# A change to a kernel

A Trainium2 kernel in raw Bass. Each change is traced through the code before it is run; then its result is given, and at the end why.

## The inputs

From the reference program:

~~~python
D_MODEL = 1024
BATCH = 1
SEQ = 256
DEPTH = 2
N_A = DEPTH // 2
N_B = DEPTH - N_A
HEAD_DIM = 64
N_MIX_HEADS = 12
N_KV_GROUPS = 2
HEADS_PER_GROUP = N_MIX_HEADS // N_KV_GROUPS
N_MEM_HEADS = 4
N_MEM = 256
L_CMP = 32
CMP_STRIDE = 16
CMP_HIDDEN = 256
L_SEL = 64
TOP_N = 16
WINDOW = 512
Q_BLOCK = 128
D_FF = 2816
CONV_WIDTH = 3
ROPE_THETA = 10000.0
EPS = 1e-6
NEG = -1e30
FORCE_BONUS = 1e4
MIX_W = N_MIX_HEADS * HEAD_DIM
MEM_W = N_MEM_HEADS * HEAD_DIM
BRANCH_KV_W = 6 * N_KV_GROUPS * HEAD_DIM
GATE_W = 3 * N_MIX_HEADS
A_IN = MIX_W + BRANCH_KV_W + GATE_W + MEM_W
B_IN = MIX_W + MEM_W
SHARED_W = 2 * MIX_W + N_MIX_HEADS
GRID_W = 64
CTX_LEN = 256
N_MIXERS = 3
NORM_EPS = 1e-6
N_MOD = 6
MLA_HEADS = 8
MLA_Q_LORA = 512
MLA_KV_LORA = 256
MLA_NOPE = 128
MLA_ROPE = 64
MLA_V = 128
CONV_DIM = D_MODEL
GQA_HEADS = 16
GQA_KV_HEADS = 8
GQA_HEAD_DIM = 128
MOE_GROUPS = 4
MOE_EXPERTS_PER_GROUP = 8
MOE_EXPERTS = MOE_GROUPS * MOE_EXPERTS_PER_GROUP
MOE_TOP_K = 2
MOE_FF = 512
def setup_inputs(seed=0):
    out = dict(first_inputs(seed))
    for name, value in second_inputs(seed + 1).items():
        if name != "x":
            out[name + "_2"] = value
    return out
def setup_inputs(seed=0):
    import zlib
    import numpy as np
    out = dict(_drawn_inputs(seed))
    spreads = {}
    factors = {'attn_norm': 3.7,
     'mem_norm': 8.0,
     'conv_b': 3.093,
     'a_gate_b': 8.0,
     'a_cmp_b1': 8.0,
     'a_cmp_b2': 4.691,
     'kv_norm': 3.705,
     'b_fgate': 32.208,
     'mla_g_q_2': 8.0,
     'mla_g_kv_2': 4.776,
     'moe_b_group_2': 20.368,
     'moe_b_expert_2': 10.257,
     'norm_ffn_g_2': 3.324}
    for name, (base, spread) in spreads.items():
        noise = np.random.default_rng([zlib.crc32(name.encode()), seed]).standard_normal(out[name].shape)
        drawn = base * np.exp(spread * noise) if base else spread * noise
        out[name] = __import__('jax').numpy.asarray(drawn.astype(out[name].dtype))
    for name, factor in factors.items():
        out[name] = (out[name] * factor).astype(out[name].dtype)
    return out
~~~

## The kernel

This version passes the check below. Parts that the changes do not touch are left out, as marked.

~~~python
from contextlib import ExitStack
import numpy as np
import concourse.bass as bass
from concourse import mybir
D = 1024
S = 256
L_CTX = 256
P = 128
KT = D // P
TC = S // P
EPS = 1e-6
DEPTH = 2
HD = 64
NH = 12
# ... lines 15 to 24 left out
L_CMP, CMP_STRIDE, CMP_HID = 32, 16, 256
N_CMP = (S - L_CMP) // CMP_STRIDE + 1
# ... lines 27 to 35 left out
SCALE_M = (NOPE + ROPE) ** -0.5
GRID_W = 64
# ... lines 38 to 51 stand in the diff
    plan += [("mem0", CH)]
    plan += [("cmp", CH)] * 4
# ... lines 54 to 56 left out
    plan += [("mem1", CH)]
    plan += [("wo1", CH)] * 2
# ... lines 59 to 75 stand in the diff
    c["ident"] = np.eye(P, dtype=f)
    c["ones"] = np.ones((P, P), f)
# ... lines 78 to 87 left out
    end = (np.arange(N_CMP) * CMP_STRIDE + L_CMP - 1)
# ... lines 89 to 96 left out
    pos = np.stack([np.arange(S) // GRID_W, np.arange(S) % GRID_W], 1).astype(f)
    ang = pos[:, :, None] * inv
# ... lines 99 to 104 stand in the diff
        sel[h, h, :] = 1.0
    c["sel"] = sel.reshape(P, -1)
    return c
CONST_W = {"ident": P, "ones": P, "before": P, "causal": 2 * P, "axial": 128, "iota": P, "tokid": 4}
SMALL_W = {"gcols": KT * 7, "modg": KT * 4, "g_q": QL // P, "g_kv": KVL // P, "ccol": KT * 2, "conv3": KT * TAPS,
           "b_fgate": NH}
def two_blocks(nc, dram, out_x):
    fp32, bf16, i32 = mybir.dt.float32, mybir.dt.bfloat16, mybir.dt.int32
    ALU = mybir.AluOpType
    ACT = mybir.ActivationFunctionType
    AX = mybir.AxisListType
    ctx = ExitStack()
    with ctx:
        def sb(name, shape, dt=fp32):
            return ctx.enter_context(nc.sbuf_tensor(name, shape, dt))
        ring = sb("ring", [P, RING, CH])
# ... lines 121 to 123 left out
        WORK = 18944
        work = sb("work", [P, WORK])
        const = {n: sb("c_" + n, [P, w]) for n, w in CONST_W.items()}
        small = {n: sb("s_" + n, [P, w]) for n, w in SMALL_W.items()}
        mod = sb("mod", [P, DEPTH, N_MOD * KT, 2])
# ... lines 129 to 141 stand in the diff
            v = work[0:parts, lo:lo + n]
            names = "abcd"[:len(shape)]
            if len(shape) == 1:
                return v
            return v.rearrange(f"p ({' '.join(names)}) -> p {' '.join(names)}", **dict(zip(names, shape)))
# ... lines 147 to 154 left out
        class Span:
            def __init__(self, sem, base, n):
                self.sem, self.base, self.n = sem, base, n
                self.end = base + n
            def at(self, k):
                return k + self.base
        slot_full = [ctx.enter_context(nc.semaphore(f"slot_full{i}")) for i in range(RING)]
        chunk_used = ctx.enter_context(nc.semaphore("chunk_used"))
# ... lines 163 to 168 left out
        dve_step = ctx.enter_context(nc.semaphore("dve_step"))
# ... lines 170 to 186 left out
        def Stage(**counts):
            return {n: K[n].span(k) for n, k in counts.items()}
# ... lines 189 to 193 left out
        XH = 16896
# ... lines 195 to 198 left out
        prod = area(XH, 2, BW)
# ... lines 200 to 254 left out
        cbuf = area(8192, 2, 2, S)
        cu = area(9216, 2, S + 2)
# ... lines 257 to 269 stand in the diff
        g4 = {n: area(RB + 784 + 16 * i, 4, G) for i, n in enumerate(("a", "e", "p", "b", "eq", "oh"))}
        e8 = {n: area(RB + 880 + 32 * i, 4, EPG) for i, n in enumerate(
# ... lines 272 to 274 left out
        dst_f = area(RB + 1224, 2, 4)
        q_f = area(RB + 1232, 2, 4)
        b_f = area(RB + 1240, 2, 4)
        q_i = work[:, RB + 1248:RB + 1256].bitcast(i32).rearrange("p (a b) -> p a b", a=2)
        b_i = work[:, RB + 1256:RB + 1264].bitcast(i32).rearrange("p (a b) -> p a b", a=2)
# ... lines 280 to 292 stand in the diff
        def sel_row(h):
            return selr[0:NH, h // 2, (h % 2) * P:(h % 2 + 1) * P]
# ... lines 295 to 351 left out
        st = {}
        def norm_stage(name, T, width=D):
# ... lines 354 to 361 left out
        def ffn_stage(name):
            st[name] = Stage(aux_loaded=16, up_ready=FT, up_copied=FT, conv_step=4 * FT, conv_a=FT, conv_b=FT,
                             silu_done=FT, gated=FT, banks_ready=1, dve_evac=1)
# ... lines 365 to 376 stand in the diff
            st["comb" + tag] = Stage(y_fetched0=32 * (T // 2), y_fetched1=32 * (T // 2), combined=T)
        st["mod"] = Stage(banks_ready=1, dve_evac=1, route_act=1)
# ... lines 379 to 440 left out
            def at(i):
                w, c = i // T, i % T
                return t[:, c, lo[w]:lo[w] + widths[w]], ps[:, i % BANKS, 0:widths[w]], 1.0
# ... lines 444 to 477 left out
        @block.sync
        def _(sp):
# ... lines 480 to 489 stand in the diff
                if whole and n0 < RING:
                    for u in range(RING):
                        load(n0 + u)
                    n0, count, whole = n0 + RING, count - RING, whole - 1
                if whole:
                    with sp.Fori(0, whole) as i:
# ... lines 496 to 502 stand in the diff
            def loads(*names):
                for name in names:
                    n0, count = first_of(name), count_of(name)
                    if count > 2 * RING:
                        load_run(n0, count)
# ... lines 508 to 544 stand in the diff
                sp.dma_start(out_x[c * P:(c + 1) * P, :], x_res[:, c, :]).then_inc(stored, 16)
            sp.wait_ge(stored, 16 * TC)
        @block.tensor
        def _(pe):
            owed = [0]
            def mm(out, lhsT, rhs, start, stop, done=None):
                ins = nc.tensor.matmul(out, lhsT, rhs, start=start, stop=stop)
                if done is not None:
                    ins.then_inc(done, 1)
                elif owed[0]:
                    ins.then_inc(chunk_used, 1)
                    owed[0] = 0
            def tr(out, rows, done=None):
                k = rows.shape[0]
                ins = nc.tensor.transpose(out, rows, const["ident"][0:k, 0:k])
                if done is not None:
                    ins.then_inc(done, 1)
                elif owed[0]:
                    ins.then_inc(chunk_used, 1)
                    owed[0] = 0
            nxt = [0]
# ... lines 566 to 572 stand in the diff
                owed[0] = 1
            def bank_free(s, i, n=BANKS):
# ... lines 575 to 578 left out
            def norm(name, T, width=D):
                s = st[name]
                per = max(1, width // BW)
                kk = min(4, width // P)
# ... lines 583 to 658 left out
            def ffn(name):
                s = st[name]
                n0 = nxt[0]
                nxt[0] += FT
                def up(t, slot, w8, first):
                    pe.wait_ge(slot_full[slot % RING], w8)
                    if not first:
                        pe.wait_ge(s["up_copied"].sem, s["up_copied"].at(t - 1))
                    w = ring[:, slot % RING, 0:KT * 256].rearrange("p (k n) -> p k n", k=KT)
                    return w
                def products(w, par, rel):
                    for f in range(2):
                        for k in range(KT):
                            ins = nc.tensor.matmul(ps[:, par, f * S:(f + 1) * S], w[:, k, f * P:(f + 1) * P],
                                                   hT[:, k, 0:S], start=k == 0, stop=k == KT - 1)
                            if rel and f == 0 and k == 0:
                                ins.then_inc(chunk_used, 1)
                            if f == 1 and k == KT - 1:
                                ins.then_inc(s["up_ready"].sem, 1)
                def down(t, slot, par, start, stop):
                    pe.wait_ge(s["gated"].sem, s["gated"].at(t + 1))
                    w = ring[:, slot % RING, KT * 256:KT * 256 + D]
                    for c in range(TC):
                        for h in range(2):
# ... lines 683 to 703 stand in the diff
            def gate_rows(name, streams):
                s = st[name]
# ... lines 706 to 718 left out
            def route(name, T):
                s = st[name]
                E0, E1, M = (t32[n].rearrange("p t g e -> p t (g e)") for n in ("E0", "E1", "M"))
                pe.wait_ge(s["aux_loaded"].sem, s["aux_loaded"].end)
                for c in range(T):
                    for k in range(KT):
                        mm(ps[:, 0, c * (G + E):(c + 1) * (G + E)], hT[:, k, c * P:(c + 1) * P], wr[:, k, :],
                           k == 0, k == KT - 1, s["route_pe"].sem if c == T - 1 and k == KT - 1 else None)
                pe.wait_ge(s["route_dve"].sem, s["route_dve"].at(3))
# ... lines 728 to 730 left out
                           q == 0, q == c)
                for c in range(T):
# ... lines 733 to 754 stand in the diff
                        if h == 0 and not first:
                            pe.wait_ge(s["xT_done"].sem, s["xT_done"].at(b * 2))
                        for k in range(4):
# ... lines 758 to 826 stand in the diff
            n_mod = count_of("mod")
            ccols = small["ccol"][:].rearrange("p (k s) -> p k s", s=2)
# ... lines 829 to 835 left out
            with pe.Fori(1, n_mod // RING) as i:
                for u in range(RING):
                    pe.wait_ge(slot_full[u], i * 16 + 16)
# ... lines 839 to 865 left out
            for kind in range(2):
                for half in range(2):
                    w = take()[0:HD, :].rearrange("p (j n) -> p j n", n=CMP_HID)
                    for j in range(16):
                        for t in range(2):
                            end = half == 1 and j == 15
# ... lines 872 to 921 left out
            pe.wait_ge(s["aux_loaded"].sem, s["aux_loaded"].end)
# ... lines 923 to 1013 left out
        def _(act):
# ... lines 1015 to 1071 left out
            def ffn(name):
# ... lines 1073 to 1079 left out
                def silu(t, par, first):
                    act.wait_ge(s["conv_a"].sem, s["conv_a"].at(t + 1))
                    if not first:
                        act.wait_ge(s["gated"].sem, s["gated"].at(t - 1))
                    nc.scalar.activation(sg[:, par, :], conv_ab[:, par, 0, :], ACT.Silu)\
                        .then_inc(s["silu_done"].sem, 1)
# ... lines 1086 to 1099 left out
            def gate_rows(name, streams):
                s = st[name]
                for i in range(2 * streams):
                    act.wait_ge(s["banks_ready"].sem, s["banks_ready"].at(i + 1))
                    nc.scalar.copy(gb[:, i // 2, (i % 2) * BW:(i % 2 + 1) * BW], ps[:, i, :])\
# ... lines 1105 to 1111 stand in the diff
                    nc.scalar.activation(sgm[:, par, :], ps[:, 2, :], ACT.Silu).then_inc(s["gate_silu"].sem, 1)
                def rows_out_(b, i, par, first=False):
                    if not first:
                        act.wait_ge(y_stored[par].sem, i * 16 + y_stored[par].base)
                    for h in range(2):
# ... lines 1117 to 1133 stand in the diff
                nc.scalar.activation(g4["e"][:, 0:T, :], g4["a"][:, 0:T, :], ACT.Exp).then_inc(s["route_act"].sem, 1)
                act.wait_ge(s["route_dve"].sem, s["route_dve"].at(2))
                nc.scalar.activation(e8["e"][:, 0:T, :], e8["t"][:, 0:T, :], ACT.Exp).then_inc(s["route_act"].sem, 1)
            def tap(name, ap):
                t = nc.dram_tensor("tap_" + name, ap.shape, ap.dtype, kind="ExternalOutput").ap()
                act.dma_start(t, ap).then_inc(tapped, 16)
                tapn[0] += 16
                act.wait_ge(tapped, tapn[0])
# ... lines 1142 to 1144 left out
            nc.scalar.activation(small["ccol"][:], small["ccol"][:], ACT.Silu).then_inc(st["mod"]["route_act"].sem, 1)
# ... lines 1146 to 1246 left out
            def moe(T, norm_name, x, tag):
# ... lines 1248 to 1275 left out
            tap("x_conv", x_res[:])
            moe(TC, "normX3", lat, "1")
# ... lines 1278 to 1285 stand in the diff
            tt, ts, stt = nc.vector.tensor_tensor, nc.vector.tensor_scalar, nc.vector.scalar_tensor_tensor
            mult, add, sub = ALU.mult, ALU.add, ALU.subtract
            def evac(name, n):
                s = st[name]
                for i in range(1, n, 2):
                    dst, src, factor = OUT[name](i)
                    v.wait_ge(s["banks_ready"].sem, s["banks_ready"].at(i + 1))
                    ts(dst, src, factor, None, mult).then_inc(s["dve_evac"].sem, 1)
# ... lines 1294 to 1310 left out
            def norm(name, x, T, gain, width=D, shift=None, dst=hT):
                s = st[name]
                inverse_rms(name, T, width)
                per, kk = max(1, width // BW), min(4, width // P)
# ... lines 1315 to 1337 left out
                v.wait_ge(s["aux_loaded"].sem, s["aux_loaded"].end)
# ... lines 1339 to 1416 left out
            def ffn(name):
                s = st[name]
                n0 = first_of(name)
                v.wait_ge(s["aux_loaded"].sem, s["aux_loaded"].end)
# ... lines 1421 to 1438 left out
                def gate(t, par, first):
                    v.wait_ge(s["silu_done"].sem, s["silu_done"].at(t + 1))
                    v.wait_ge(s["conv_b"].sem, s["conv_b"].at(t + 1))
                    if not first:
                        v.wait_ge(chunk_used, t + (n0 - 1))
                    tt(gT[:, par, :], sg[:, par, :], conv_ab[:, par, 1, :], mult).then_inc(s["gated"].sem, 1)
# ... lines 1445 to 1472 left out
            def route(name, T):
# ... lines 1474 to 1478 left out
                iota = lambda w: const["iota"][:, 0:w].unsqueeze(1).broadcast_to([P, T, w])
                red = lambda out, src, op: link(v, nc.vector.tensor_reduce(out, src, AX.X, op))
                L = lambda ins: link(v, ins)
# ... lines 1482 to 1488 left out
                v.wait_ge(s["route_pe"].sem, s["route_pe"].at(1))
# ... lines 1490 to 1492 left out
                v.wait_ge(s["route_act"].sem, s["route_act"].at(1))
# ... lines 1494 to 1496 left out
                v.wait_ge(s["aux_loaded"].sem, s["aux_loaded"].end)
# ... lines 1498 to 1515 left out
                v.wait_ge(s["route_act"].sem, s["route_act"].at(2))
# ... lines 1517 to 1530 left out
                for k in range(2):
                    tt(wts[:, k, 0:T], sv(f"w{k}"), sv("wr"), mult)
                    for t in range(T):
                        ins = tt(t32[f"E{k}"][:, t], g["oh"][:, t, :].unsqueeze(2).broadcast_to([P, G, EPG]),
                                 e[f"o{k}"][:, t, :].unsqueeze(1).broadcast_to([P, G, EPG]), mult)
                    L(ins)
# ... lines 1537 to 1576 stand in the diff
                        nc.vector.tensor_copy(xeT[:, par, 4 * h:4 * h + 4, :],
                                              ps[:, h, :].rearrange("p (a b) -> p a b", a=4))\
                            .then_inc(s["xT_done"].sem, 1)
                def hidden(b, par):
                    v.wait_ge(s["gate_silu"].sem, s["gate_silu"].at(b + 1))
                    v.wait_ge(s["upm_ready"].sem, s["upm_ready"].at(b + 1))
                    tt(hm[:, par, :], sgm[:, par, :], ps[:, 3, :], mult).then_inc(s["hidden_done"].sem, 1)
                def hidden_T(b, par):
                    v.wait_ge(s["hT_ready"].sem, s["hT_ready"].at(b + 1))
# ... lines 1586 to 1599 stand in the diff
                for c in range(T):
                    y0, y1 = y01[:, c % 2, 0, :], y01[:, c % 2, 1, :]
# ... lines 1602 to 1608 left out
            v.wait_ge(s["banks_ready"].sem, s["banks_ready"].end)
            n = DEPTH * N_MOD * KT
            tt(mod[:].rearrange("p l k s -> p (l k) s"), ps[:, 0, 0:2 * n].rearrange("p (k s) -> p k s", s=2),
               bmod.unsqueeze(2).broadcast_to([P, n, 2]), add).then_inc(s["dve_evac"].sem, 1)
# ... lines 1613 to 1668 left out
            row = lambda a: a.unsqueeze(1).broadcast_to([P, NH, N_CMP])
# ... lines 1670 to 1780 left out
            def moe(T, norm_name, x, tag, layer):
# ... lines 1782 to 1816 left out
        def _(pool):
            def aux(name, pairs):
                s = st[name]
                for dst, src in pairs:
                    pool.dma_start(dst, src).then_inc(s["aux_loaded"].sem, 16)
# ... lines 1822 to 1828 stand in the diff
                        out=xe[:, b % 2, :], out_offset=None, in_=f_rows[:, :],
# ... lines 1830 to 1849 left out
            aux("end1", [(fg_row, dram["first_final_g"])])
# ... lines 1851 to 1857 stand in the diff
                fetch("comb" + tag, T)
# ... lines 1859 to 1873 left out
def row(vec):
    return np.broadcast_to(vec.reshape(1, -1), (P, vec.size))
def dense_chunks(i):
# ... lines 1877 to 1883 left out
    def ffn(l):
        up, down = i["w_up"][l], i["w_down"][l]
# ... lines 1886 to 1890 left out
    for kind in range(2):
# ... lines 1892 to 1912 left out
    for t in range(KT):
        b, c, u = (w[:, q * D + t * P:q * D + (t + 1) * P] for q in range(3))
        yield tiles(np.concatenate([c, b, u], 1))
# ... lines 1916 to 1926 stand in the diff
        out[name] = i[key].reshape(DEPTH * E, P, CH)
# ... lines 1928 to 1956 left out
def kernel(**inputs):
# ... lines 1958 to 1961 left out
    dram = {n: nc.dram_tensor("in_" + n, a.shape, mybir.dt.from_np(a.dtype), kind="ExternalInput").ap()
# ... lines 1963 to 1967 left out
~~~

## The check

Each version is built for the chip and then run in the instruction-level simulator with its race detector on. The run must end, and the outputs must be finite and agree with the reference within bounds. A version can fail by a data race, a semaphore race, a deadlock, NaN or inf, wrong values, a read of memory that it has not written, or a refusal by the build. The simulator fills memory that was never written with NaN and refuses most reads of bytes that still belong to an earlier tile.

## Change 1, to the kernel above

~~~diff
--- before.py
+++ after.py
@@ -38,14 +38,16 @@
 G, EPG = 4, 8
 E = G * EPG
 FF = 512
-SLOTS = 128
+SLOTS = 64
 FFK = FF // P
+GR = E // 2
 CH = 4096
 RING = 6
 BANKS = 8
 BW = 512
-def n_blocks(tokens):
-    return E - 1 + 2 * tokens // SLOTS
+def n_pairs(tokens):
+    return GR - 1 + 2 * tokens // SLOTS
+NPAIR = n_pairs(2 * S)
 def stream_plan():
     plan = [("mod", CH)] * (DEPTH * N_MOD * D // BW)
     plan += [("a_in", KT * min(BW, A_IN - i * BW)) for i in range(-(-A_IN // BW))]
@@ -59,17 +61,19 @@
     plan += [("ffn1", KT * 256 + D)] * FT
     plan += [("dq", CH), ("dkv", KT * (KVL + ROPE)), ("uqn", CH), ("uqp", CH // 2), ("ukv", CH)]
     plan += [("mla_o", CH)] * 2
-    plan += [("moe0", CH)] * (3 * n_blocks(2 * S))
     plan += [("conv_in", KT * 384)] * KT + [("conv_out", CH)] * 2
-    plan += [("moe1", CH)] * (3 * n_blocks(S))
     return plan
 PLAN = stream_plan()
 def first_of(name):
     return next(i for i, (n, _) in enumerate(PLAN) if n == name)
 def count_of(name):
     return sum(n == name for n, _ in PLAN)
-DENSE = [i for i, (n, _) in enumerate(PLAN) if not n.startswith("moe")]
-ROW = {n: r for r, n in enumerate(DENSE)}
+MOE_AT = [first_of("conv_in"), len(PLAN)]
+def last_dense(n, slot):
+    return n - 1 - (n - 1 - slot) % RING
+def landed_at(n, experts_before=None):
+    layers = int(n >= MOE_AT[0]) if experts_before is None else experts_before
+    return 16 * (n // RING + 1) + 16 * GR * layers
 def shape_constants():
     f = np.float32
     c = {}
@@ -99,6 +103,14 @@
     ax = np.stack([np.cos(ang), np.sin(ang)], 1).astype(f)
     c["axial"] = ax.reshape(TC, P, 64).transpose(1, 0, 2).reshape(P, -1)
     c["iota"] = np.tile(np.arange(P, dtype=f), (P, 1))
+    e = np.arange(E)
+    r = np.zeros((P, 5, E), f)
+    r[:E, 0] = (e[:, None] // 2 < e[None, :] // 2) & (e[:, None] % 2 == 0)
+    r[:E, 1] = (e[:, None] % 2 == 0)
+    r[:, 2] = e // 2
+    r[:, 3] = (e % 2) * SLOTS
+    r[:, 4] = (np.arange(P) // 2 + 1)[:, None]
+    c["router"] = r
     c["tokid"] = (np.arange(4)[None, :] * P + np.arange(P)[:, None]).astype(f)
     sel = np.zeros((P, NH, P), f)
     for h in range(NH):
@@ -129,13 +141,11 @@
         gs = sb("gs", [P, KT, 2])
         sums, var, rvar, rstd = (sb(n, [P, 4]) for n in ("sums", "var", "rvar", "rstd"))
         mx, nmx, pmx, psums, pinv = (sb(n, [P, 2, 2]) for n in ("mx", "nmx", "pmx", "psums", "pinv"))
-        blk_f, blk_i = sb("blk_f", [1, 40]), sb("blk_i", [1, 40], i32)
-        slot_i = sb("slot_i", [P, 40], i32)
         dest_i = sb("dest_i", [P, 2, 4], i32)
         wts = sb("wts", [P, 2, 4])
         ps = ctx.enter_context(nc.psum_tensor("ps", [P, BANKS, BW], fp32))
         f_rows = nc.dram_tensor("f_rows", [4 * P, D], fp32, kind="Internal").ap()
-        y_rows = nc.dram_tensor("y_rows", [n_blocks(4 * P) * SLOTS, D], fp32, kind="Internal").ap()
+        y_rows = nc.dram_tensor("y_rows", [NPAIR * P, D], fp32, kind="Internal").ap()
         def area(lo, *shape, parts=P):
             n = int(np.prod(shape))
             assert lo + n <= WORK, (lo, shape)
@@ -257,13 +267,16 @@
         cz = area(9732, 2, S)
         fg_row = area(0, D)
         xe = area(0, 2, D)
-        xeT = area(2048, 2, KT, SLOTS)
+        xeT = area(2048, 2, KT, P)
         sgm = area(4096, 2, FF)
         hm = area(5120, 2, FF)
-        hmT = area(6144, 2, FFK, SLOTS)
+        hmT = area(6144, 2, FFK, P)
         ym = area(7168, 2, D)
         y01 = area(9216, 2, 2, D)
         fN = area(9216, 4, D)
+        slot_i = area(13312, NPAIR).bitcast(i32)
+        need_i = area(13344, E, parts=1).bitcast(i32)
+        tab_i = area(13376, NPAIR, parts=1).bitcast(i32)
         RB = 14336
         lg = area(RB, 4, G + E)
         t32 = {n: area(RB + 144 + 128 * i, 4, G, EPG) for i, n in enumerate(("prod", "E0", "E1", "M", "P2"))}
@@ -280,13 +293,21 @@
         nbT = area(RB + 1264, P)
         pst = area(RB + 1392, E)
         pend = area(RB + 1424, 1)
-        past = area(RB + 1425, 40)
-        onA = area(RB + 1465, 2, P)
-        onB = area(RB + 1721, 2, 40)
-        wr = area(RB + 1804, KT, G + E)
-        bg_r = area(RB + 2092, G)
-        be_r = area(RB + 2096, G, EPG)
-        assert RB + 2128 <= XH
+        past = area(RB + 1425, NPAIR)
+        onA = area(RB + 1473, 2, P)
+        onB = area(RB + 1729, 2, NPAIR)
+        wr = area(RB + 1792, KT, G + E)
+        bg_r = area(RB + 2080, G)
+        be_r = area(RB + 2084, G, EPG)
+        rt = area(RB + 2116, 5, E)
+        nbm = area(RB + 2276, P)
+        rest = area(RB + 2404, E + 1)
+        pad_f = area(RB + 2437, E + 1)
+        pad_i = area(RB + 2470, E + 1).bitcast(i32)
+        rk = area(RB + 2503, 2, 4)
+        rk_f = area(RB + 2511, 2, 4)
+        rk_i = work[:, RB + 2519:RB + 2527].bitcast(i32).rearrange("p (a b) -> p a b", a=2)
+        assert RB + 2527 <= XH
         def squares(c, width):
             b = 4 + 2 * (c % 2)
             return ps[:, b:b + 2, :].rearrange("p a b -> p (a b)")[:, 0:width]
@@ -365,12 +386,12 @@
         def gate_stage(name, streams):
             st[name] = Stage(diag_done=streams, banks_ready=2 * streams, act_evac=2 * streams)
         def expert_stages(T, tag):
-            nb = n_blocks(T * P)
+            nb = n_pairs(T * P)
             st["frows" + tag] = Stage(banks_ready=2 * T, act_evac=T, dve_evac=T, f_stored=16 * T)
-            st["route" + tag] = Stage(aux_loaded=48, route_pe=4 + 2 * T, route_dve=6 + 2 * T, route_act=2)
+            st["route" + tag] = Stage(aux_loaded=64, route_pe=5 + 2 * T, route_dve=7 + 2 * T, route_act=2)
             st["moe" + tag] = Stage(
-                rows_gathered0=8 * (nb + 1), rows_gathered1=8 * (nb + 1),
-                xT_ready=2 * (nb + 1), xT_done=2 * (nb + 1), gate_ready=nb, upm_ready=nb, gate_silu=nb,
+                rows_gathered0=8 * (nb + 1), rows_gathered1=8 * (nb - 1),
+                xT_ready=2 * nb, xT_done=2 * nb, gate_ready=nb, upm_ready=nb, gate_silu=nb,
                 hidden_done=nb, hT_ready=nb, hT_done=nb, down_ready=2 * nb, down_done=2 * nb,
                 y_stored0=8 * (nb + 1), y_stored1=8 * (nb - 1))
             gate_stage("g2_" + tag, T // TC)
@@ -480,10 +501,14 @@
             sp.dma_start(x_res[:], dram["x"].rearrange("(c p) d -> p c d", p=P)).then_inc(x_loaded, 16)
             sp.dma_start(c_res[:], dram["mem"].rearrange("(c p) d -> p c d", p=P)).then_inc(mem_loaded, 16)
             def load(n):
-                if n >= RING:
+                if MOE_AT[0] <= n < MOE_AT[0] + RING:
+                    s = st["moe0"]
+                    through = s[("gate_ready", "upm_ready", "down_ready")[(n % RING) // 2]]
+                    sp.wait_ge(through.sem, through.end)
+                elif n >= RING:
                     sp.wait_ge(chunk_used, n - RING + 1)
                 w = PLAN[n][1]
-                sp.dma_start(ring[:, n % RING, 0:w], dram["dense"][ROW[n], :, 0:w]).then_inc(slot_full[n % RING], 16)
+                sp.dma_start(ring[:, n % RING, 0:w], dram["dense"][n, :, 0:w]).then_inc(slot_full[n % RING], 16)
             def load_run(n0, count):
                 w = PLAN[n0][1]
                 whole = count // RING
@@ -496,7 +521,7 @@
                         for u in range(RING):
                             sp.wait_ge(chunk_used, i * RING + (n0 + u - RING + 1))
                             sp.dma_start(ring[:, (n0 + u) % RING, 0:w],
-                                         dram["dense"][bass.ds(i * RING + (ROW[n0] + u), 1), :, 0:w]
+                                         dram["dense"][bass.ds(i * RING + (n0 + u), 1), :, 0:w]
                                          .rearrange("a p n -> p (a n)")).then_inc(slot_full[(n0 + u) % RING], 16)
                 for n in range(n0 + whole * RING, n0 + count):
                     load(n)
@@ -508,37 +533,32 @@
                     else:
                         for n in range(n0, n0 + count):
                             load(n)
-            def load_experts(layer, T, tag):
-                nb = n_blocks(T * P)
-                n0 = first_of("moe" + tag)
+            def load_experts(layer, tag):
+                s = st["moe" + tag]
+                n0 = MOE_AT[layer]
+                weights = [dram["w_gate"], dram["w_up"], dram["w_down"]]
+                through = [(s["gate_ready"], 1), (s["upm_ready"], 1), (s["down_ready"], 2)]
+                def put(kind, g):
+                    for q in range(2):
+                        sp.dma_start(ring[:, 2 * kind + q, :], weights[kind][bass.ds(g * 2 + (layer * E + q), 1), :, :]
+                                     .rearrange("a p n -> p (a n)")).then_inc(slot_full[2 * kind + q], 16)
+                for kind in range(3):
+                    n = last_dense(n0, 2 * kind + 1)
+                    sp.wait_ge(chunk_used, max(n, last_dense(n0, 2 * kind)) + 1)
+                    put(kind, 0)
                 after(sp, "route" + tag)
-                def expert(b):
-                    return sp.value_load(blk_i[0:1, bass.ds(b, 1)], min_val=0, max_val=E - 1)
-                def chunk(n, wait, which, e):
-                    sp.wait_ge(chunk_used, wait)
-                    sp.dma_start(ring[:, n % RING, :], which[bass.ds(e + layer * E, 1), :, :]
-                                 .rearrange("a p n -> p (a n)")).then_inc(slot_full[n % RING], 16)
-                e = expert(0)
-                chunk(n0, n0 - RING + 1, dram["w_gate"], e)
-                chunk(n0 + 1, n0 - RING + 2, dram["w_up"], e)
-                with sp.Fori(0, (nb - 1) // 2) as i:
-                    for u in range(2):
-                        k = n0 + 2 + 3 * u
-                        e = expert(i * 2 + (u + 1))
-                        chunk(k, i * 6 + (k - RING + 1), dram["w_gate"], e)
-                        chunk(k + 1, i * 6 + (k - RING + 2), dram["w_up"], e)
-                        e = expert(i * 2 + u)
-                        chunk(k + 2, i * 6 + (k - RING + 3), dram["w_down"], e)
-                n = n0 + 3 * nb - 1
-                e = expert(nb - 1)
-                chunk(n, n - RING + 1, dram["w_down"], e)
+                with sp.Fori(1, GR) as g:
+                    pairs = sp.value_load(need_i[0:1, bass.ds(g * 2, 1)], min_val=1, max_val=NPAIR)
+                    for kind, (t, each) in enumerate(through):
+                        sp.wait_ge(t.sem, pairs * each + t.base)
+                        put(kind, g)
             loads("mod", "a_in", "mem0", "cmp", "wo0", "ffn0", "b_in", "shared", "mem1", "wo1", "ffn1")
             after(sp, "normM1")
             sp.dma_start(c_res[:], dram["ctx"].rearrange("(c p) d -> p c d", p=P)).then_inc(ctx_loaded, 16)
             loads("dq", "dkv", "uqn", "uqp", "ukv", "mla_o")
-            load_experts(0, 4, "0")
+            load_experts(0, "0")
             loads("conv_in", "conv_out")
-            load_experts(1, TC, "1")
+            load_experts(1, "1")
             f = st["final"]
             for c in range(TC):
                 sp.wait_ge(f["rows_scaled"].sem, f["rows_scaled"].at(c + 1))
@@ -566,7 +586,7 @@
             def take():
                 n = nxt[0]
                 nxt[0] += 1
-                pe.wait_ge(slot_full[n % RING], 16 * (n // RING + 1))
+                pe.wait_ge(slot_full[n % RING], landed_at(n))
                 return ring[:, n % RING, :]
             def used():
                 assert not owed[0]
@@ -683,21 +703,20 @@
                             ins = nc.tensor.matmul(ps[:, 4 + 2 * c + h, :], gT[:, par, c * P:(c + 1) * P],
                                                    w[:, h * BW:(h + 1) * BW], start=start, stop=stop)
                     ins.then_inc(s["banks_ready"].sem if stop else chunk_used, 1)
-                loads = lambda n: 16 * (n // RING + 1)
                 rel = owed[0]
                 owed[0] = 0
-                products(up(0, n0, loads(n0), True), 0, rel)
-                products(up(1, n0 + 1, loads(n0 + 1), True), 1, 0)
+                products(up(0, n0, landed_at(n0), True), 0, rel)
+                products(up(1, n0 + 1, landed_at(n0 + 1), True), 1, 0)
                 down(0, n0, 0, True, False)
                 whole = (FT - 2) // RING
                 with pe.Fori(0, whole) as i:
                     for u in range(RING):
                         t = 2 + u
-                        w = up(i * RING + t, n0 + t, i * 16 + loads(n0 + t), False)
+                        w = up(i * RING + t, n0 + t, i * 16 + landed_at(n0 + t), False)
                         products(w, u % 2, 0)
                         down(i * RING + (t - 1), n0 + t - 1, (u + 1) % 2, False, False)
                 for t in range(2 + whole * RING, FT):
-                    products(up(t, n0 + t, loads(n0 + t), False), t % 2, 0)
+                    products(up(t, n0 + t, landed_at(n0 + t), False), t % 2, 0)
                     down(t - 1, n0 + t - 1, (t - 1) % 2, False, False)
                 down(FT - 1, n0 + FT - 1, (FT - 1) % 2, False, True)
                 owed[0] = 1
@@ -733,22 +752,26 @@
                     mm(ps[0:E, 2, 0:P], M[:, c, :], const["ones"][:], c == 0, c == T - 1,
                        s["route_pe"].sem if c == T - 1 else None)
                 pe.wait_ge(s["route_dve"].sem, s["route_dve"].at(4))
-                mm(ps[:, 3, 0:E], nbT[0:E, :], const["before"][0:E, 0:E], True, True)
-                mm(ps[0:E, 4, 0:1], const["before"][0:E, 0:E], nbT[0:E, 0:1], True, False)
-                mm(ps[0:E, 4, 0:1], const["ident"][0:E, 0:E], nbT[0:E, 0:1], False, True, s["route_pe"].sem)
+                mm(ps[0:E, 7, 0:P], const["ident"][0:E, 1:E + 1], nbT[0:E, :], True, True, s["route_pe"].sem)
                 pe.wait_ge(s["route_dve"].sem, s["route_dve"].at(5))
-                mm(ps[0:1, 5, 0:40], const["ones"][0:E, 0:1], past[0:E, :], True, True, s["route_pe"].sem)
+                mm(ps[:, 3, 0:E], nbm[0:E, :], rt[0:E, 0, :], True, True)
+                mm(ps[:, 3, E:2 * E], nbm[0:E, :], rt[0:E, 1, :], True, True)
+                mm(ps[0:E, 4, 0:1], rt[0:E, 0, :], nbm[0:E, 0:1], True, False)
+                mm(ps[0:E, 4, 0:1], const["ident"][0:E, 0:E], nbm[0:E, 0:1], False, True)
+                mm(ps[0:E, 4, 1:2], rt[0:E, 1, :], nbm[0:E, 0:1], True, True, s["route_pe"].sem)
+                pe.wait_ge(s["route_dve"].sem, s["route_dve"].at(6))
+                mm(ps[0:1, 5, 0:NPAIR], rt[0:E, 1, 0:1], past[0:E, :], True, True, s["route_pe"].sem)
                 for r in range(2 * T):
-                    pe.wait_ge(s["route_dve"].sem, s["route_dve"].at(5 + r + 1))
-                    mm(ps[:, 6, 0:40], onA[:, r % 2, :], onB[:, r % 2, :], r == 0, r == 2 * T - 1,
+                    pe.wait_ge(s["route_dve"].sem, s["route_dve"].at(6 + r + 1))
+                    mm(ps[:, 6, 0:NPAIR], onA[:, r % 2, :], onB[:, r % 2, :], r == 0, r == 2 * T - 1,
                        s["route_pe"].sem)
             def experts(name, T):
                 s = st[name]
-                nb = n_blocks(T * P)
+                nb = n_pairs(T * P)
+                layer = int(name[-1])
                 n0 = nxt[0]
-                nxt[0] += 3 * nb
                 fetched = [s["rows_gathered0"], s["rows_gathered1"]]
-                loads = lambda n: 16 * (n // RING + 1)
+                assert not owed[0] and nb % 2 == 1
                 def rows_T(b, i, par, first=False):
                     pe.wait_ge(fetched[par].sem, i * 16 + fetched[par].at(16))
                     for h in range(2):
@@ -758,69 +781,49 @@
                             rows = xe[:, par, :].rearrange("t (p k) -> t k p", k=KT)[:, 4 * h + k, :]
                             ins = nc.tensor.transpose(ps[:, h, k * P:(k + 1) * P], rows, const["ident"][:])
                         ins.then_inc(s["xT_ready"].sem, 1)
-                def gate(b, n, full, par, rel, first=False):
-                    pe.wait_ge(slot_full[n % RING], full)
+                def landed(kind, loads):
+                    for q in range(2):
+                        before = landed_at(last_dense(n0, 2 * kind + q), layer)
+                        pe.wait_ge(slot_full[2 * kind + q], loads + before)
+                def products(bank, xT, kind, row, kk, c0, done):
+                    for k in range(kk):
+                        for q in range(2):
+                            ins = nc.tensor.matmul(ps[q * SLOTS:(q + 1) * SLOTS, bank, :],
+                                                   xT[:, k, q * SLOTS:(q + 1) * SLOTS],
+                                                   ring[:, 2 * kind + q, k * row + c0:k * row + c0 + BW],
+                                                   start=k == 0, stop=k == kk - 1)
+                    ins.then_inc(done.sem, 1)
+                def pair(b, i, par, first=False, more=True):
+                    loads = pe.value_load(tab_i[0:1, bass.ds(b, 1)], min_val=16, max_val=16 * GR)
+                    landed(0, loads)
                     pe.wait_ge(s["xT_done"].sem, s["xT_done"].at(b * 2 + 2))
                     if not first:
                         pe.wait_ge(s["gate_silu"].sem, s["gate_silu"].at(b))
-                    w = ring[:, n % RING, :].rearrange("p (k n) -> p k n", k=KT)
-                    for k in range(KT):
-                        ins = nc.tensor.matmul(ps[:, 2, :], xeT[:, par, k, :], w[:, k, :], start=k == 0,
-                                               stop=k == KT - 1)
-                        if k == 0 and rel:
-                            ins.then_inc(chunk_used, 1)
-                    ins.then_inc(s["gate_ready"].sem, 1)
-                def up(b, n, full, par, first=False):
-                    pe.wait_ge(slot_full[n % RING], full)
+                    products(2, xeT[:, par], 0, FF, KT, 0, s["gate_ready"])
+                    landed(1, loads)
                     if not first:
                         pe.wait_ge(s["hidden_done"].sem, s["hidden_done"].at(b))
-                    w = ring[:, n % RING, :].rearrange("p (k n) -> p k n", k=KT)
-                    for k in range(KT):
-                        ins = nc.tensor.matmul(ps[:, 3, :], xeT[:, par, k, :], w[:, k, :], start=k == 0,
-                                               stop=k == KT - 1)
-                        if k == 0:
-                            ins.then_inc(chunk_used, 1)
-                    ins.then_inc(s["upm_ready"].sem, 1)
-                def hidden_T(b, par):
+                    products(3, xeT[:, par], 1, FF, KT, 0, s["upm_ready"])
+                    if more:
+                        rows_T(b + 1, i + par, 1 - par)
                     pe.wait_ge(s["hidden_done"].sem, s["hidden_done"].at(b + 1))
                     for k in range(FFK):
                         rows = hm[:, par, :].rearrange("t (p k) -> t k p", k=FFK)[:, k, :]
                         ins = nc.tensor.transpose(ps[:, 4, k * P:(k + 1) * P], rows, const["ident"][:])
                     ins.then_inc(s["hT_ready"].sem, 1)
-                def down(b, n, full, par, first=False):
-                    pe.wait_ge(slot_full[n % RING], full)
+                    landed(2, loads)
                     pe.wait_ge(s["hT_done"].sem, s["hT_done"].at(b + 1))
-                    w = ring[:, n % RING, :].rearrange("p (k n) -> p k n", k=FFK)
                     for h in range(2):
-                        if h == 0 and not first:
-                            pe.wait_ge(s["down_done"].sem, s["down_done"].at(b * 2))
-                        for k in range(FFK):
-                            ins = nc.tensor.matmul(ps[:, 5 + h, :], hmT[:, par, k, :],
-                                                   w[:, k, h * BW:(h + 1) * BW], start=k == 0, stop=k == FFK - 1)
-                            if k == 0 and h == 0:
-                                ins.then_inc(chunk_used, 1)
-                        ins.then_inc(s["down_ready"].sem, 1)
-                rel = owed[0]
-                owed[0] = 0
+                        if not first:
+                            pe.wait_ge(s["down_done"].sem, s["down_done"].at(b * 2 - 1 + h))
+                        products(5 + h, hmT[:, par], 2, D, FFK, h * BW, s["down_ready"])
                 rows_T(0, 0, 0, first=True)
-                gate(0, n0, loads(n0), 0, rel, first=True)
-                up(0, n0 + 1, loads(n0 + 1), 0, first=True)
-                rows_T(1, 0, 1)
-                def pair(i, first):
+                pair(0, 0, 0, first=True)
+                pair(1, 0, 1)
+                with pe.Fori(1, nb // 2) as i:
                     for u in range(2):
-                        b, n, par = i * 2 + (1 + u), n0 + 2 + 3 * u, (1 + u) % 2
-                        gate(b, n, i * 16 + loads(n), par, True)
-                        hidden_T(i * 2 + u, u)
-                        up(b, n + 1, i * 16 + loads(n + 1), par)
-                        down(i * 2 + u, n + 2, i * 16 + loads(n + 2), u, first and u == 0)
-                        rows_T(i * 2 + (2 + u), i + 1, u)
-                pair(0, True)
-                with pe.Fori(1, (nb - 1) // 2) as i:
-                    pair(i, False)
-                n = n0 + 3 * nb - 1
-                hidden_T(nb - 1, (nb - 1) % 2)
-                down(nb - 1, n, loads(n), (nb - 1) % 2)
-                owed[0] = 1
+                        pair(i * 2 + u, i, u)
+                pair(nb - 1, nb // 2, 0, more=False)
             s = st["mod"]
             pe.wait_ge(const_loaded, CONST_LOADS * 16)
             pe.wait_ge(s["route_act"].sem, s["route_act"].at(1))
@@ -1105,7 +1108,7 @@
                         .then_inc(s["act_evac"].sem, 1)
             def experts(name, T):
                 s = st[name]
-                nb = n_blocks(T * P)
+                nb = n_pairs(T * P)
                 y_stored = [s["y_stored0"], s["y_stored1"]]
                 def silu(b, par):
                     act.wait_ge(s["gate_ready"].sem, s["gate_ready"].at(b + 1))
@@ -1117,17 +1120,16 @@
                         act.wait_ge(s["down_ready"].sem, s["down_ready"].at(b * 2 + (h + 1)))
                         nc.scalar.copy(ym[:, par, h * BW:(h + 1) * BW], ps[:, 5 + h, :]).then_inc(s["down_done"].sem, 1)
                     act.wait_ge(s["down_done"].sem, s["down_done"].at(b * 2 + 2))
-                    act.dma_start(y_rows[bass.ds(b * SLOTS, SLOTS), :], ym[:, par, :]).then_inc(y_stored[par].sem, 16)
-                silu(0, 0)
-                def pair(i, first):
+                    act.dma_start(y_rows[bass.ds(b * P, P), :], ym[:, par, :]).then_inc(y_stored[par].sem, 16)
+                def two(i, first):
                     for u in range(2):
-                        silu(i * 2 + (1 + u), (1 + u) % 2)
+                        silu(i * 2 + u, u)
                         rows_out_(i * 2 + u, i, u, first)
-                pair(0, True)
-                with act.Fori(1, (nb - 1) // 2) as i:
-                    pair(i, False)
-                b = nb - 1
-                rows_out_(b, b // 2, b % 2)
+                two(0, True)
+                with act.Fori(1, nb // 2) as i:
+                    two(i, False)
+                silu(nb - 1, 0)
+                rows_out_(nb - 1, nb // 2, 0)
             def route(name, T):
                 s = st[name]
                 act.wait_ge(s["route_dve"].sem, s["route_dve"].at(1))
@@ -1278,8 +1280,9 @@
             tap("x_moe1", x_res[:])
             tap("wts", wts[:])
             tap("dest", dest_i[:])
-            tap("slot", slot_i[:])
-            tap("blk", blk_i[:])
+            tap("slot", slot_i)
+            tap("tab", tab_i)
+            tap("need", need_i)
             closing_norm("final")
         @block.vector
         def _(v):
@@ -1537,40 +1540,59 @@
                 flat = lambda n: t32[n][:, 0:T].rearrange("p t g e -> p t (g e)")
                 tt(flat("M"), flat("E0"), flat("E1"), add).then_inc(s["route_dve"].sem, 1)
                 v.wait_ge(s["route_pe"].sem, s["route_pe"].at(2))
-                L(ts(nbT[0:E, :], ps[0:E, 2, 0:P], 0.0, None, ALU.is_gt))
-                for j in range(1, T):
-                    ins = stt(nbT[0:E, :], ps[0:E, 2, 0:P], float(j * SLOTS), nbT[0:E, :], ALU.is_gt, add)
-                    if j < T - 1:
+                L(ts(nbT[0:E, :], ps[0:E, 2, 0:P], float(SLOTS + 1), 1.0, ALU.is_ge, add))
+                for j in range(2, T * P // SLOTS):
+                    ins = stt(nbT[0:E, :], ps[0:E, 2, 0:P], float(j * SLOTS + 1), nbT[0:E, :], ALU.is_ge, add)
+                    if j < T * P // SLOTS - 1:
                         L(ins)
                 ins.then_inc(s["route_dve"].sem, 1)
                 v.wait_ge(s["route_pe"].sem, s["route_pe"].at(3))
-                L(ts(pst, ps[:, 3, 0:E], float(SLOTS), None, mult))
-                L(nc.vector.tensor_copy(pend[0:E, :], ps[0:E, 4, 0:1]))
-                ts(past[0:E, :], const["iota"][0:E, 0:40], pend[0:E, :], None, ALU.is_ge).then_inc(s["route_dve"].sem, 1)
-                L(tt(flat("P2"), ps[:, 1, 0:T * E].rearrange("p (t n) -> p t n", t=T),
-                     pst.unsqueeze(1).broadcast_to([P, T, E]), add))
+                tt(nbm[0:E, :], nbT[0:E, :], ps[0:E, 7, 0:P], ALU.max).then_inc(s["route_dve"].sem, 1)
+                v.wait_ge(s["route_pe"].sem, s["route_pe"].at(4))
+                nc.vector.memset(pad_f[:, E:E + 1], 0.0)
+                ts(rest[:, 0:E], ps[:, 3, E:2 * E], -1.0, float(n_pairs(T * P)), mult, add)
+                L(ts(rest[0:E, E:E + 1], ps[0:E, 4, 1:2], -1.0, float(n_pairs(T * P)), mult, add))
+                tt(pad_f[:, 0:E], rest[:, 0:E], rt[:, 2, :], mult)
+                L(tt(pad_f[0:E, E:E + 1], rest[0:E, E:E + 1], rt[0:E, 4, 0:1], mult))
+                L(nc.vector.tensor_copy(pad_i, pad_f))
+                L(ts(pad_i, pad_i, GR.bit_length() - 1, None, ALU.logical_shift_right))
+                L(nc.vector.tensor_copy(pad_f, pad_i))
+                L(tt(pst, ps[:, 3, 0:E], pad_f[:, 0:E], add))
+                L(tt(pend[0:E, :], ps[0:E, 4, 0:1], pad_f[0:E, E:E + 1], add))
+                ts(past[0:E, :], const["iota"][0:E, 0:NPAIR], pend[0:E, :], None, ALU.is_ge)\
+                    .then_inc(s["route_dve"].sem, 1)
+                nc.vector.tensor_copy(need_i, pst[0:1, :])
+                L(stt(pst, pst, float(P), rt[:, 3, :], mult, add))
+                before = ps[:, 1, 0:T * E].rearrange("p (t n) -> p t n", t=T)
                 for k in range(2):
-                    L(tt(flat("prod"), flat(f"E{k}"), flat("P2"), mult))
+                    L(tt(flat("prod"), flat(f"E{k}"), before, mult))
+                    red(rk[:, k, 0:T], flat("prod"), add)
+                    L(tt(flat("prod"), flat(f"E{k}"), pst.unsqueeze(1).broadcast_to([P, T, E]), mult))
                     red(dst_f[:, k, 0:T], flat("prod"), add)
+                L(nc.vector.tensor_copy(rk_i[:, :, 0:T], rk[:, :, 0:T]))
+                L(ts(rk_i[:, :, 0:T], rk_i[:, :, 0:T], SLOTS.bit_length() - 1, None, ALU.logical_shift_right))
+                L(nc.vector.tensor_copy(rk_f[:, :, 0:T], rk_i[:, :, 0:T]))
+                L(tt(dst_f[:, :, 0:T], dst_f[:, :, 0:T], rk[:, :, 0:T], add))
+                L(stt(dst_f[:, :, 0:T], rk_f[:, :, 0:T], float(SLOTS), dst_f[:, :, 0:T], mult, add))
                 L(nc.vector.tensor_copy(dest_i[:, :, 0:T], dst_f[:, :, 0:T]))
-                ts(q_i[:, :, 0:T], dest_i[:, :, 0:T], SLOTS - 1, None, ALU.bitwise_and)
-                L(ts(b_i[:, :, 0:T], dest_i[:, :, 0:T], 7, None, ALU.logical_shift_right))
+                ts(q_i[:, :, 0:T], dest_i[:, :, 0:T], P - 1, None, ALU.bitwise_and)
+                L(ts(b_i[:, :, 0:T], dest_i[:, :, 0:T], P.bit_length() - 1, None, ALU.logical_shift_right))
                 nc.vector.tensor_copy(q_f[:, :, 0:T], q_i[:, :, 0:T])
                 L(nc.vector.tensor_copy(b_f[:, :, 0:T], b_i[:, :, 0:T]))
                 for r in range(2 * T):
                     k, c = r // T, r % T
                     if r >= 2:
-                        v.wait_ge(s["route_pe"].sem, s["route_pe"].at(4 + r - 1))
+                        v.wait_ge(s["route_pe"].sem, s["route_pe"].at(5 + r - 1))
                     ts(onA[:, r % 2, :], const["iota"][:], q_f[:, k, c:c + 1], None, ALU.is_equal)
-                    ts(onB[:, r % 2, :], const["iota"][:, 0:40], b_f[:, k, c:c + 1], const["tokid"][:, c:c + 1],
+                    ts(onB[:, r % 2, :], const["iota"][:, 0:NPAIR], b_f[:, k, c:c + 1], const["tokid"][:, c:c + 1],
                        ALU.is_equal, mult).then_inc(s["route_dve"].sem, 1)
                 v.wait_ge(s["route_pe"].sem, s["route_pe"].end)
-                L(ts(blk_f[:], ps[0:1, 5, 0:40], float(E - 1), None, ALU.min))
-                nc.vector.tensor_copy(blk_i[:], blk_f[:])
-                nc.vector.tensor_copy(slot_i[:], ps[:, 6, 0:40]).then_inc(s["route_dve"].sem, 1)
+                L(ts(past[0:1, :], ps[0:1, 5, 0:NPAIR], 16.0, 16.0, mult, add))
+                nc.vector.tensor_copy(tab_i, past[0:1, :])
+                nc.vector.tensor_copy(slot_i, ps[:, 6, 0:NPAIR]).then_inc(s["route_dve"].sem, 1)
             def experts(name, T):
                 s = st[name]
-                nb = n_blocks(T * P)
+                nb = n_pairs(T * P)
                 def rows_T(b, par):
                     for h in range(2):
                         v.wait_ge(s["xT_ready"].sem, s["xT_ready"].at(b * 2 + (h + 1)))
@@ -1586,14 +1608,15 @@
                     nc.vector.tensor_copy(hmT[:, par, :, :], ps[:, 4, :].rearrange("p (a b) -> p a b", a=4))\
                         .then_inc(s["hT_done"].sem, 1)
                 rows_T(0, 0)
-                hidden(0, 0)
-                rows_T(1, 1)
-                with v.Fori(0, (nb - 1) // 2) as i:
+                def pair(b, par):
+                    hidden(b, par)
+                    rows_T(b + 1, 1 - par)
+                    hidden_T(b, par)
+                with v.Fori(0, nb // 2) as i:
                     for u in range(2):
-                        hidden_T(i * 2 + u, u)
-                        hidden(i * 2 + (1 + u), (1 + u) % 2)
-                        rows_T(i * 2 + (2 + u), u)
-                hidden_T(nb - 1, (nb - 1) % 2)
+                        pair(i * 2 + u, u)
+                hidden(nb - 1, 0)
+                hidden_T(nb - 1, 0)
             def combine(name, T, x):
                 s = st[name]
                 fetched = [s["y_fetched0"], s["y_fetched1"]]
@@ -1822,7 +1845,7 @@
             def experts(name, T):
                 s = st[name]
                 fetched = [s["rows_gathered0"], s["rows_gathered1"]]
-                for b in range(n_blocks(T * P) + 1):
+                for b in range(n_pairs(T * P)):
                     if b >= 2:
                         pool.wait_ge(s["xT_ready"].sem, s["xT_ready"].at(2 * b - 2))
                     nc.gpsimd.indirect_dma_start(
@@ -1851,7 +1874,7 @@
             def moe(T, before, tag, layer):
                 after(pool, before)
                 aux("route" + tag, [(wr, dram["w_route"][layer]), (bg_r, dram["b_group"][layer]),
-                                    (be_r, dram["b_expert"][layer])])
+                                    (be_r, dram["b_expert"][layer]), (rt, dram["router"])])
                 after(pool, "frows" + tag, "route" + tag)
                 experts("moe" + tag, T)
                 after(pool, "moe" + tag)
@@ -1916,11 +1939,11 @@
     yield from columns(i["conv_w_out_2"][0])
 def layout(i):
     out = shape_constants()
-    dense = np.zeros((len(DENSE), P, CH), np.float32)
+    dense = np.zeros((len(PLAN), P, CH), np.float32)
     for r, c in enumerate(dense_chunks(i)):
-        assert c.shape[1] == PLAN[DENSE[r]][1], (r, c.shape, PLAN[DENSE[r]])
+        assert c.shape[1] == PLAN[r][1], (r, c.shape, PLAN[r])
         dense[r, :, :c.shape[1]] = c
-    assert r == len(DENSE) - 1
+    assert r == len(PLAN) - 1
     out["dense"] = dense
     out["x"], out["mem"], out["ctx"] = i["x"][0], i["mem"][0], i["ctx_2"][0]
     for name, key in (("w_gate", "moe_w_gate_2"), ("w_up", "moe_w_up_2"), ("w_down", "moe_w_down_2")):
~~~

### Trace

1. Hunks in order.
   - Constants: SLOTS 64, GR 16, `n_pairs`, NPAIR. Expert chunks leave PLAN; new `MOE_AT`, `last_dense`, `landed_at`.
   - New DRAM constant `router` [128,5,32].
   - `blk_*` and `slot_i` tensors go; `y_rows` gets NPAIR*128 rows.
   - Work areas: `slot_i`, `need_i`, `tab_i` at 13312 and up; router scratch moved after RB.
   - Stage counts for route and moe.
   - SP: `load`, `load_run`, `load_experts` (ring slots, slot_full, chunk_used, need_i).
   - PE: `take`, ffn waits, route (banks 3, 4, 5, 6, 7), experts (banks 0 to 6, tab_i).
   - ACT: experts order, taps.
   - DVE: router arithmetic, experts order.
   - Pool: gather count, `rt` load. Host: dense layout.

2. Sizes. `n_pairs(512)` = 15+16 = 31 and `n_pairs(256)` = 15+8 = 23. Can groups need more? Each needs max(1, ceil(n/64)) with n its larger expert. With 1024 assignments over 16 groups the sum is at most (1024+16*63)/64 = 31.75. An empty group adds only 1/64, so 31 holds. The 256-token bound works likewise.

3. Work layout from RB: past 1425+31=1456, below 1473; onA ends 1729; onB 1791, below 1792; wr 2080; bg_r 2084; be_r 2116; rt 2276; nbm 2404; rest 2437; pad_f 2470; pad_i 2503; rk, rk_f and rk_i reach 2527. RB+2527 = 16863, under XH 16896. slot_i is 13312..13343, need_i 13344..13376, tab_i 13376..13407. fN and y01 both end at 13312. Other users of that gap lie in omitted lines.

4. Route counts. DVE increments: two early ones, M 3, nbT 4, nbm 5, past 6, then 2T one-hots, then the final copy: 7+2T. PE: logits 1, counts 2, bank 7 gives 3, bank 4 gives 4, bank 5 gives 5, then 2T: 5+2T. One-hot r=2 waits for 5+1=6, the matmul of r=0, which read the same parity. Loads are four times 16 = 64, matching `aux_loaded=64` with `rt`.

5. Router operands. `ident[0:E,1:E+1]` shifts rows: output m is nbT[m+1], row 31 zero. The max makes even rows hold the pair maximum. `rt[:,0]` sums even rows of earlier groups, `rt[:,1]` all groups. Bank 3 has two groups in one bank, but the first is finished before the second start; the Trainium skill's PSUM page says a start clears bits, not data. Bank 4 columns 0 and 1 follow likewise. Could bank 7 still hold something live? PE writes it after route_dve 4, behind DVE's odd-bank evacuations in its queue.

6. Padding. rest = nb minus total; start(g) gains floor(rest*g/16), end gains floor(rest*(g+1)/16), so end(g)=start(g+1) and the last end is nb. `GR.bit_length()-1` is 4, an integer shift on int32. pad_f column 32 is memset on all partitions before rows 0:32 are filled, so pad_i reads written bytes. The pst copy to need_i precedes the overwrite of pst on the in-order DVE queue.

7. Destination. For rank 70 of odd expert 2g+1: 128*start + 64 + 70 + 64 = 128*(start+1) + 70, which is pair start+1, upper half, row 6. Correct. Bank 1 still holds ranks, and each tt has just one PSUM input. q=dest&127 and b=dest>>7 feed the one-hots. Empty slots gather token 0, a written row.

8. tab_i is 16*g+16: 16 for the first pair, 256 for the last. Columns 23..30 on the small layer become 272 but are not loaded by PE. need_i[2g] is at least g, so at least 1 in the SP loop, and at most 30. Does PE load tab_i too early? `rows_T(0...)` first waits rows_gathered0, issued by pool after `after(pool, ..., "route" + tag)`. That orders it.

9. Ring counts. `last_dense` finds the last chunk below n0 in each slot; its landed value plus 16*(g+1) is the exact slot_full count. Conv chunks add 256. The second layer adds 256 through `layer`. Ten conv chunks cover all six slots. Can the next group overwrite weights in use? SP waits gate_ready at start(g), upm_ready at start(g), and down_ready at 2*start(g). Those follow the last reading matmul, so only then do new loads land. The first expert load waits chunk_used n+1; chunk_used now counts just dense chunks, consistently with `n - RING + 1`. The first six conv loads instead wait the moe0 ends.

10. PE experts, nb=31: pairs 0 and 1, then i=1..14 covering 2..29, then 30 with `more=False`. Pair 29 calls rows_T(30,15,0), waiting 256 = the sixteen even gathers; odd gathers give 240 = 8*30. Pool issues exactly 31. Buffer xe is reused after xT_ready 2b-2, right for b-2.

11. Matmuls write partitions 0:64 and 64:128 of one bank with interleaved accumulation. Does the second start wipe the first? The PSUM page makes the zero region the quadrants written, so the halves are independent, and different column tiles may share a bank. The increment on the last matmul is sound: the tensor-engine page has matmuls completing in order. Slices reach k*512+512 = 4096 for gate and 3*1024+1024 = 4096 for down.

12. Reuse. Bank 2 waits gate_silu b, bank 3 hidden_done b. Bank 5 at pair b waits down_done 2b-1 and bank 6 waits 2b: precisely the copies of pair b-1. Bank 4 is protected by hT_done b of the previous pair, and hm by DVE's wait for hT_ready in `hidden_T`. sgm of b-2 was read before hidden_done b-1, which PE passed earlier. xeT parity is rewritten after xT_ready of the next rows, behind the products in PE order.

13. Progress. DVE runs hidden(b), rows_T(b+1), hidden_T(b), the order PE produces them. ACT runs silu(b), rows_out(b); PE needs silu(b), then down copies of b-1. SP needs only past pairs. No cycle. y_stored is 16 even and 15 odd stores: 256 and 240, matching. The `owed` assertion closes because the norm's transposes without `done` flush it.

14. No fault appears in printed lines. The riskiest accesses are ring slots refilled by run-time group; `sp.wait_ge(t.sem, pairs * each + t.base)` with `landed` closes them. Residual doubt is area 13312 and partition-64 outputs at build. The forecast is a pass.

Verdict before the run: it passes the check (chance of passing: 77 in 100).

### Result

The version failed with a data race.

~~~text
RaceCondition: Single-core race (core 0)
WRITE(work) without proper synchronization with prior op READ(work) which is DVE instruction #1767, but this WRITE is only synchronized with DVE instructions through #1765.
Prior Instruction I-10872 : DVE TensorCopy out=[dt.int32@work_set+13344:[[18944, 1], [1, 32]]] in=[dt.float32@work_set+15728:[[18944, 1], [1, 32]]] 
Current Instruction I-10873 : DVE TensorScalarPtr out=[dt.float32@work_set+15728:[[18944, 128], [1, 32]]] in=[dt.float32@work_set+15728:[[18944, 128], [1, 32]], 128, dt.float32@work_set+16548:[[18944, 128], [1, 32]]] op0=AluOpType.mult reverse0=False op1=AluOpType.add reverse1=False apply_transpose=False is_tensor_scalar_addr=False is_scalar_tensor_tensor=True is_tensor_tensor_scan=False negate_second_output=False  update:S[dve_step]++1
~~~

## Trying a fix

The current instruction, I-10873, multiplies `pst` by 128 and adds `rt[:, 3, :]` in place: it writes work+15728, which is RB+1392. The prior I-10872, DVE #1767, copies row 0 of those 32 words into `need_i` at 13344. The change added that copy without `L`. The wait before the write reaches only #1765, the linked `pend` add; #1766 is `past`. So the write may overtake the read, and the first groups' starts in `need_i` could be scaled. Step 6 relied on queue order, which the check does not accept. The repair must wait for the copy before the in-place write; `L` on the copy does so and leaves the stage counts alone. The other unlinked operations in the printed router lines touch disjoint bytes up to the next link or wait.

~~~diff
--- before.py
+++ after.py
@@ -1562,5 +1562,5 @@
                 ts(past[0:E, :], const["iota"][0:E, 0:NPAIR], pend[0:E, :], None, ALU.is_ge)\
                     .then_inc(s["route_dve"].sem, 1)
-                nc.vector.tensor_copy(need_i, pst[0:1, :])
+                L(nc.vector.tensor_copy(need_i, pst[0:1, :]))
                 L(stt(pst, pst, float(P), rt[:, 3, :], mult, add))
                 before = ps[:, 1, 0:T * E].rearrange("p (t n) -> p t n", t=T)
~~~

The link increments `dve_step` on the copy and makes DVE wait before the in-place `pst` write, so read and write are ordered. `route_dve` keeps its 7+2T increments, since `dve_step` is separate and used by the neighbouring links. No space is added. The run stopped early, so the expert ring, the run-time waits on `need_i` and `tab_i`, and the 13312 area are still untested; that is the main risk, though their printed counts agree. Chance of passing: 75 in 100.

The patched version passed the check.

The run confirms the cause: with the copy linked, the check passes and shows no second fault behind this one; the patched version was not run on a chip. The patch cures the fault with the one wait that the pair lacked. It takes back no part of the change. The bare `tab_i` copy stayed as it was and passed.

## Why change 1 failed

In this check a Vector write after an earlier Vector instruction's read of the same bytes needs a wait or an explicit drain between them; that this pair lacked it comes from the message. Before the change nothing overwrote `pst` behind a bare read: its one later reader in `route`, the `P2` sum, was itself wrapped in `L`, and it wrote `P2`.

On a chip the pair is unclear. The Trainium skill's VectorE page measures stale same-engine reads after writes, not this write-after-read, and says a next instruction that is not held starts early. A stale order would put scaled starts into `need_i`.

The trace in hindsight. Step 6 went wrong: "The pst copy to need_i precedes the overwrite of pst on the in-order DVE queue." It took issue order for completion order. The printed code gave the hint: neighbouring dependent lines are wrapped in `L`, which is `link(v, ins)`, and the bare `tensor_copy` has neither `L` nor `then_inc`.

Step 8's "at most 30" for `need_i` holds only if the copy reads `pst` before the `stt` scales it. Step 14's "No fault appears in printed lines" fell with step 6, since both lines of the racing pair are printed.

To carry over. When a rewrite adds a Vector instruction, check the next instructions on that engine for a write to what it reads, and for a read or a write of what it writes. Before such an instruction the engine needs a wait that covers the added instruction (for an increment made by it or by a later compute instruction of that engine, or for another engine's increment made behind such a wait), or an explicit drain; an increment that nobody waits for is not enough.
